# A change to a kernel

A Trainium2 kernel in raw Bass. Each change is traced through the code before it is run; then its result is given, and at the end why.

## The inputs

From the reference program:

~~~python
D_MODEL = 1024
BATCH = 1
SEQ = 512
DEPTH = 1
PLE_DIM = 256
RET_HEADS = 4
RET_QK_DIM = 128
RET_V_DIM = 256
RET_QK_WIDTH = RET_HEADS * RET_QK_DIM
RET_V_WIDTH = RET_HEADS * RET_V_DIM
RET_CHUNK = 128
ROPE_BASE = 10000.0
CONV_CH = D_MODEL
CONV_WIDTH = 31
N_EXPERTS = 32
TOP_K = 4
D_FF = D_MODEL
SWIGLU_LIMIT = 7.0
SWIGLU_ALPHA = 1.702
MOE_BLOCK = 128
EPS = 1e-6
IN_WIDTHS = (RET_QK_WIDTH, RET_QK_WIDTH, RET_V_WIDTH, RET_V_WIDTH, CONV_CH, CONV_CH, D_MODEL, D_MODEL)
IN_WIDTH = 2 * RET_QK_WIDTH + 2 * RET_V_WIDTH + 2 * CONV_CH + 2 * D_MODEL
kernel_name = "hybrid_retention_conformer_moe_block"
_drawn_inputs = setup_inputs
def setup_inputs(seed: int = 0) -> dict:
    key = jax.random.key(seed)
    ks = jax.random.split(key, 24)
    f32 = jnp.float32
    L, D = DEPTH, D_MODEL
    def nrm(k, shape, fan_in):
        return jax.random.normal(k, shape, f32) * (fan_in ** -0.5)
    def gain(k, shape):
        return 1.0 + 0.02 * jax.random.normal(k, shape, f32)
    def small(k, shape):
        return 0.01 * jax.random.normal(k, shape, f32)
    return {
        "x": jax.random.normal(ks[0], (BATCH, SEQ, D), f32),
        "p": jax.random.normal(ks[1], (DEPTH, BATCH, SEQ, PLE_DIM), f32),
        "g_mix": gain(ks[2], (L, D)),
        "w_in": nrm(ks[3], (L, D, IN_WIDTH), D),
        "ret_gn_w": gain(ks[4], (L, RET_V_WIDTH)),
        "w_ret_out": nrm(ks[5], (L, RET_V_WIDTH, D), RET_V_WIDTH),
        "w_dw": nrm(ks[6], (L, CONV_WIDTH, CONV_CH), CONV_WIDTH),
        "b_dw": small(ks[7], (L, CONV_CH)),
        "conv_ln_w": gain(ks[8], (L, CONV_CH)),
        "conv_ln_b": small(ks[9], (L, CONV_CH)),
        "w_conv_out": nrm(ks[10], (L, CONV_CH, D), CONV_CH),
        "b_conv_out": small(ks[11], (L, D)),
        "w_o": nrm(ks[12], (L, D, D), D),
        "g_ffn": gain(ks[13], (L, D)),
        "w_router": nrm(ks[14], (L, D, N_EXPERTS), D),
        "b_router": small(ks[15], (L, N_EXPERTS)),
        "w_gu": nrm(ks[16], (L, N_EXPERTS, D, 2 * D_FF), D),
        "b_gu": small(ks[17], (L, N_EXPERTS, 2 * D_FF)),
        "w_down": nrm(ks[18], (L, N_EXPERTS, D_FF, D), D_FF),
        "b_down": small(ks[19], (L, N_EXPERTS, D)),
        "g_ple": gain(ks[20], (L, D)),
        "w_ple_gate": nrm(ks[21], (L, D, D), D),
        "w_ple_proj": nrm(ks[22], (L, PLE_DIM, D), PLE_DIM),
        "g_final": gain(ks[23], (D,)),
    }
def setup_inputs(seed=0):
    import zlib
    import numpy as np
    out = dict(_drawn_inputs(seed))
    spreads = {}
    factors = {'ret_gn_w': 2.815,
     'conv_ln_b': 3.869,
     'b_gu': 8.0,
     'b_down': 8.0,
     'g_ple': 140.208,
     'g_final': 24.608,
     'b_dw': 3.156,
     'b_conv_out': 2.849}
    for name, (base, spread) in spreads.items():
        noise = np.random.default_rng([zlib.crc32(name.encode()), seed]).standard_normal(out[name].shape)
        drawn = base * np.exp(spread * noise) if base else spread * noise
        out[name] = __import__('jax').numpy.asarray(drawn.astype(out[name].dtype))
    for name, factor in factors.items():
        out[name] = (out[name] * factor).astype(out[name].dtype)
    return out
~~~

## The kernel

This version passes the check below. Parts that the changes do not touch are left out, as marked.

~~~python
from contextlib import ExitStack
import concourse.bass as bass
from concourse import mybir
from concourse.alu_op_type import AluOpType as ALU
F32 = mybir.dt.float32
F32R = mybir.dt.float32r
I32 = mybir.dt.int32
U32 = mybir.dt.uint32
ACT = mybir.ActivationFunctionType
AX_X = mybir.AxisListType.X
P = 128
T = 512
D = 1024
TT = T // P
CT = D // P
NCOL = 512
HEADS, DK, DV = 4, 128, 256
HALF = DK // 2
TAPS = 31
NE, TOPK = 32, 4
FF = 1024
PLE = 256
LIMIT, ALPHA = 7.0, 1.702
EPS = 1e-6
CAP = 96
PASSES = -(-T // CAP)
EMPTY = 4096
SLOTS = 12
GU_SLOTS = 8
COL_Q, COL_K, COL_V, COL_G = 0, 512, 1024, 2048
COL_GLU_A, COL_GLU_B, COL_MRET, COL_MCONV = 3072, 4096, 5120, 6144
CH_GLU, CH_QK, CH_V, CH_G, CH_MC, CH_MR, CH_YR, CH_YC, CH_WO, CHUNKS = 0, 4, 6, 8, 10, 12, 14, 16, 18, 20
CHUNK_DECAY = [(1.0 - 2.0 ** (-5 - h)) ** P for h in range(HEADS)]
DVE_PAIRS, POOL_PAIRS = (0, 2, 3), (1,)
CONV_STEPS = {3: 6, 4: 5, 5: 6, 6: 5, 7: 6, 8: 6, 9: 5, 10: 6}
CONV_START = 6
TAP_ROWS = TAPS * CT // 2
PR_MIX, PR_GN, PR_BDW, PR_LNW, PR_LNB, PR_BCO, PR_FFN, PR_PLE = (8 * i for i in range(8))
class Chain:
    def __init__(self, eng, sem, base=0):
        self.eng, self.sem, self.base, self.n = eng, sem, base, 0
    def mark(self, ins):
        ins.then_inc(self.sem, 1)
        self.n += 1
        return self.n
    def wait(self, n):
        self.eng.wait_ge(self.sem, self.base + n)
    def link(self, ins):
        self.wait(self.mark(ins))
def build_layer(nc, t):
    with ExitStack() as ctx:
        base = -(-nc.sbuf_base // 64) * 64
        def at(name, kb, shape, dt=F32):
            return nc.alloc_sbuf_tensor_at(name, shape, dt, offset=base + int(kb * 1024))
        def sem(name):
            return ctx.enter_context(nc.semaphore(name))
        bank = [ctx.enter_context(nc.psum_tensor(f"bank{i}", [P, 512], F32)) for i in range(8)]
        x = at("x", 0, [P, TT, D])
        ident = at("ident", 16, [P, P])
        par = at("par", 16.5, [P, 64])
        wdw = at("wdw", 16.75, [P, 2, TAP_ROWS])
        bexp = at("bexp", 17.75, [P, NE, 16])
        w_rout = at("w_rout", 20.75, [P, CT, NE])
        b_rout = at("b_rout", 21.75, [P, NE])
# ... lines 65 to 76 left out
        dk_col, eps = cst[:, 160:164], cst[:, 164:165]
        tok_tab = at("tok_tab", 23.8125, [P, NE + 1], U32)
        asg_tab = at("asg_tab", 23.96875, [P, NE + 1], U32)
        idx_g = at("idx_g", 24.125, [P, 1], U32)
        idx_s = at("idx_s", 24.15625, [P, 1], U32)
        M = 24.1875
        raw = [at(f"raw{s}", M + 4 * s, [P, 2, NCOL]) for s in range(4)]
        whi = [at(f"whi{s}", M + 16 + 4 * s, [P, 2, NCOL], F32R) for s in range(4)]
        wlo = [at(f"wlo{s}", M + 32 + 4 * s, [P, 2, NCOL], F32R) for s in range(4)]
        h_hi = at("h_hi", M + 48, [P, CT, T], F32R)
        h_lo = at("h_lo", M + 64, [P, CT, T], F32R)
        cin = at("cin", M + 80, [P, CT, T + TAPS - 1])
        cv = at("cv", M + 97, [P, CT, T])
        q = at("q", M + 113, [P, TT, HEADS, 2, HALF])
        k = at("k", M + 121, [P, TT, HEADS, 2, HALF])
        v = at("v", M + 129, [P, TT, D])
        g = at("g", M + 145, [P, TT, D])
        xn = at("xn", M + 145, [P, TT, D])
        rows = at("rows", M + 113, [P, 3, P])
        brow = at("brow", M + 117, [NE, 2 * FF])
        R = M + 161
        rope = at("rope", R, [P, 4, TT, HALF])
        dmask = at("dmask", R + 4, [P, HEADS, P])
        dq = at("dq", R + 6, [P, HEADS, P])
        sgb = at("sgb", R + 8, [P, 4, T])
        gs = [at(f"gs{i}", R + 8 + 2 * i, [P, T]) for i in range(2)]
        rot_a = at("rot_a", R + 18, [P, HEADS, 2, HALF])
        rot_b = at("rot_b", R + 20, [P, HEADS, 2, HALF])
        rot_pa = at("rot_pa", R + 12, [P, HEADS, 2, HALF])
        rot_pb = at("rot_pb", R + 14, [P, HEADS, 2, HALF])
        tapped = at("tapped", R + 16, [P, T])
        q_T = at("q_T", R + 8, [P, HEADS, P])
        qd_T = at("qd_T", R + 10, [P, HEADS, P])
        k_T = at("k_T", R + 12, [P, HEADS, P])
        s_T = at("s_T", R + 14, [P, HEADS, P])
        kd = at("kd", R + 16, [P, HEADS, DK])
        state = at("state", R + 18, [P, HEADS, DV])
        bn = at("bn", R + 22, [P, HEADS, 6])
        mv = small[:, 8:40].rearrange("p (t h a) -> p t h a", h=HEADS, a=2)
        sm_c = at("sm_c", M + 80, [P, CT, T])
        sm_r = at("sm_r", R + 4, [P, CT, T])
        r_hi = at("r_hi", M + 113, [P, CT, T], F32R)
        r_lo = at("r_lo", M + 129, [P, CT, T], F32R)
        c_hi = at("c_hi", M + 145, [P, CT, T], F32R)
        c_lo = at("c_lo", M + 97, [P, CT, T], F32R)
        sq = [at(f"sq{i}", R + 2 * i, [P, T]) for i in range(2)]
        lsum = at("lsum", R + 20, [P, T])
        lrs = at("lrs", R + 20, [P, T])
        lsg = [at(f"lsg{i}", R + 2 * i, [P, T]) for i in range(2)]
        mx_hi = at("mx_hi", M + 113, [P, CT, T], F32R)
        mx_lo = at("mx_lo", M + 129, [P, CT, T], F32R)
        xn2 = at("xn2", M + 32, [P, TT, D])
        f_T = at("f_T", M + 113, [P, CT, T])
        p_in = at("p_in", M, [P, TT, PLE])
        wpp = at("wpp", M + 8, [P, 2, D])
        p_T = at("p_T", M + 129, [P, 2, T])
        pp = at("pp", M + 16, [P, TT, D])
        lg = at("lg", R + 20, [P, TT, NE])
        msk = at("msk", R + 20.5, [P, TT, NE])
        top = at("top", R + 21, [P, TT, 8])
        topi = at("topi", R + 21.125, [P, TT, 8], U32)
# ... lines 138 to 167 left out
        hf_rows = nc.dram_tensor("hf_rows", (T, D), F32, kind="Internal").ap()
        y_rows = nc.dram_tensor("y_rows", (T * TOPK, D), F32, kind="Internal").ap()
# ... lines 170 to 186 left out
        cv_ready = sem("cv_ready")
        cv_pool_ready = sem("cv_pool_ready")
        ls_ready = sem("ls_ready")
        ln_mean = sem("ln_mean")
# ... lines 191 to 200 left out
        q_ready = sem("q_ready")
        k_ready = sem("k_ready")
        bexp_ready = sem("bexp_ready")
        bexp_done = sem("bexp_done")
# ... lines 205 to 207 left out
        qT_ready = sem("qT_ready")
# ... lines 209 to 282 left out
        pool_own = sem("pool_own")
        sp_waited = sem("sp_waited")
        pool_waited = sem("pool_waited")
        def tap(kk, ct):
            r = kk * CT + ct
            return wdw[:, r // TAP_ROWS, r % TAP_ROWS:r % TAP_ROWS + 1]
        def col(first, ct):
            return par[:, first + ct:first + ct + 1]
        def rotate(engine, own, dst, table, b, a, s, done, queue):
            if b:
                queue.wait_ge(done, b)
            cos, sin = (rope[:, table + i, b, :].unsqueeze(1).unsqueeze(1).to_broadcast([P, HEADS, 2, HALF])
                        for i in range(2))
            own.mark(engine.tensor_tensor(a[:], dst[:, b], cos, ALU.mult))
            own.link(engine.tensor_tensor(s[:], dst[:, b], sin, ALU.mult))
            own.mark(engine.tensor_tensor(dst[:, b, :, 0, :], a[:, :, 0, :], s[:, :, 1, :], ALU.subtract))
            engine.tensor_tensor(dst[:, b, :, 1, :], a[:, :, 1, :], s[:, :, 0, :], ALU.add).then_inc(done, 1)
        w_granules = lambda w: w.rearrange("(s k p) n -> s p k n", k=2, p=P)
        win_g, wret_g, wconv_g, wo_g, wpg_g = map(w_granules, (t.w_in, t.w_ret_out, t.w_conv_out, t.w_o, t.w_ple_gate))
        PAR_DMAS, TAB_DMAS = 11, 8
        K_TURNED = {(10, 3): 0, (12, 1): 2, (13, 0): 3}
        RET_TURNED = {(14, 1): (0, 1), (14, 2): (2, 3), (14, 3): (4, 5, 6, 7)}
        block = ctx.enter_context(nc.Block())
        @block.sync
        def _(sp):
# ... lines 308 to 310 left out
            def chunk(src, c, column):
                for s in range(4):
                    if not isinstance(c, int) or c > 0:
                        sp.wait_ge(lo_ready, 4 * (c - 1) + s + 1)
                    sp.dma_start(raw[s][:], src[s, :, :, bass.ds(column, NCOL)]).then_inc(raw_in[s], 16)
# ... lines 316 to 331 left out
            def load_slot(e, s):
                if s < GU_SLOTS:
                    src = gu_w[bass.ds(e, 1), s].rearrange("o p n -> (o p) n")
                    dst = wslot[s][:]
                else:
                    src = dn_w[bass.ds(e, 1), s - GU_SLOTS].rearrange("o p k n -> (o p) k n")
                    dst = wslot[s][:].rearrange("p (k n) -> p k n", k=2)
                sp.dma_start(dst, src).then_inc(w_in_s[s], 16)
            def load_expert(n, e):
                for s in range(SLOTS):
                    if s == 7:
                        sp.wait_ge(gu_done, 4 * n)
                    elif s == 11:
                        sp.wait_ge(y_done, 2 * n)
                    else:
                        sp.wait_ge(slot_used, 10 * (n - 1) + (s + 1 if s < 7 else s))
                    load_slot(e, s)
# ... lines 349 to 384 left out
            sp.wait_ge(out_sem, 16 * TT)
        def pe_chunk(pe, c, hi, lo, stationary, ready=None, after=None):
            for s in range(4):
                pe.wait_ge(lo_ready, 4 * c + s + 1)
# ... lines 389 to 407 left out
        def turn(pe, i, src, ct):
            if i >= 4:
                pe.wait_ge(turned_out, i - 3)
            for tt in range(TT):
                tr = nc.tensor.transpose(bank[4 + i % 4][:, tt * P:(tt + 1) * P],
                                         src[:, tt, ct * P:(ct + 1) * P], ident[:])
            tr.then_inc(turned, 1)
        @block.tensor
        def _(pe):
# ... lines 417 to 436 left out
            def turn_qk(j):
                if j == 0:
                    pe.wait_ge(q_ready, TT)
                    pe.wait_ge(k_ready, TT)
                    pe.wait_ge(bexp_ready, 1)
                else:
# ... lines 443 to 450 left out
            def scores(j):
                pe.wait_ge(qT_ready, j + 1)
                pe.wait_ge(kT_ready, j + 1)
                if j:
                    pe.wait_ge(state_ready, j)
                for h in range(HEADS):
                    mm = nc.tensor.matmul(bank[6][:, h * P:(h + 1) * P], k_T[:, h, :], q_T[:, h, :],
                                          start=True, stop=True)
                mm.then_inc(sc_done, 1)
# ... lines 460 to 475 left out
            def retention(c):
                def after(s):
                    if (c, s) in steps:
                        f, j = steps[c, s]
                        f(j)
                return after
            for c in range(CH_MC, CH_MR + 1):
                pe_chunk(pe, c, h_hi, h_lo, True, after=retention(c))
            def turn_ret(s):
                if s == 1:
                    pe.wait_ge(gated, 1)
                for ct in {0: (), 1: (0, 1), 2: (2, 3), 3: (4, 5, 6, 7)}[s]:
                    turn(pe, CT + ct, g, ct)
            pe_chunk(pe, CH_MR + 1, h_hi, h_lo, True, after=turn_ret)
            def layer_norm(c):
                def after(s):
                    if (c, s) == (CH_YR, 0):
                        pe.wait_ge(ls_ready, 1)
                        pe.wait_ge(turned_out, CT + 5)
                        nc.tensor.matmul(bank[4][:], ones[:], lsum[:], start=True, stop=True).then_inc(ln_mean, 1)
                    if (c, s) == (CH_YR, 3):
                        for ct in range(CT):
                            pe.wait_ge(ln_sq, ct + 1)
                            nc.tensor.matmul(bank[5][:], ones[:], sq[ct % 2][:], start=(ct == 0),
                                             stop=(ct == CT - 1)).then_inc(ln_sq_used, 1)
                return after
# ... lines 502 to 506 left out
            def mixed_ready(kt):
                pe.wait_ge(mix_lo, kt + 1)
# ... lines 509 to 519 left out
            for tt in range(TT):
                for ct in range(CT):
                    pe.wait_ge(turned_out, 2 * CT + ct + 1) if tt == 0 else None
                    mm = nc.tensor.matmul(bank[0][:, tt * NE:(tt + 1) * NE], f_T[:, ct, tt * P:(tt + 1) * P],
                                          w_rout[:, ct, :], start=(ct == 0), stop=(ct == CT - 1))
            mm.then_inc(lg_done, 1)
            def embed(tiles):
                for i in tiles:
                    tt, n2 = i // 2, i % 2
                    if i >= 2:
                        pe.wait_ge(pp_ready, i - 1)
                    for kt in range(2):
                        mm = nc.tensor.matmul(bank[2 + i % 2][:], p_T[:, kt, tt * P:(tt + 1) * P],
                                              wpp[:, kt, n2 * NCOL:(n2 + 1) * NCOL], start=(kt == 0), stop=(kt == 1))
                    mm.then_inc(pp_done, 1)
# ... lines 535 to 543 left out
            def turn_x(c):
                pe.wait_ge(gathered, 16 * (c + 1))
                for kt in range(CT):
                    tr = nc.tensor.transpose(bank[6 + kt // 4][:, (kt % 4) * CAP:(kt % 4 + 1) * CAP],
                                             xg[0:CAP, kt * P:(kt + 1) * P], ident[0:CAP, 0:CAP])
                    if kt % 4 == 3:
                        tr.then_inc(xt_done, 1)
            def expert(n, c):
                pe.wait_ge(xT_ready, 2 * c + 2)
                def gate_up(s, b):
                    for i in range(4):
                        mt = 2 * b + i % 2 + CT * (i // 2)
                        mm = nc.tensor.matmul(bank[b][:, i * CAP:(i + 1) * CAP], wslot[s][:, mt * P:(mt + 1) * P],
                                              x_T[:, s, :], start=(s == 0 and i == 0), stop=(s == GU_SLOTS - 1),
                                              skip_group_check=True)
                    return mm
# ... lines 560 to 587 left out
            def tables(m):
                pe.wait_ge(oh_ready, m + 1)
                for i in range(TT * TOPK):
                    mm = nc.tensor.matmul(bank[4][0:CAP, 0:2 * NE], oha[:, i // TOPK, i % TOPK, :],
                                          ohb[:, i // TOPK, i % TOPK].rearrange("p w e -> p (w e)"),
                                          start=(i == 0), stop=(i == TT * TOPK - 1))
                mm.then_inc(tab_done, 1)
            def pass_end(passes):
                pe.wait_ge(xT_ready, passes * 2 * (NE + 1))
                pe.wait_ge(yr_ready, passes * 2 * NE + 2)
# ... lines 598 to 624 left out
            def turn_tile(tt):
                pe.wait_ge(x2_ready, tt + 1)
                if tt >= 2:
                    pe.wait_ge(x_lo_ready, 2 * tt - 2)
                for ct in range(CT):
                    tr = nc.tensor.transpose(bank[4 + 2 * (tt % 2) + ct // 4][:, (ct % 4) * P:(ct % 4 + 1) * P],
                                             x[:, tt, ct * P:(ct + 1) * P], ident[:])
                    if ct % 4 == 3:
                        tr.then_inc(x_turned, 1)
# ... lines 634 to 655 left out
        def _(act):
            par_rows = [(t.g_mix, PR_MIX), (t.ret_gn_w, PR_GN), (t.b_dw, PR_BDW), (t.conv_ln_w, PR_LNW),
                        (t.conv_ln_b, PR_LNB), (t.b_conv_out, PR_BCO), (t.g_ffn, PR_FFN), (t.g_ple, PR_PLE)]
            for vec, first in par_rows:
                act.dma_start(rows[first:first + CT, 0, :], vec.rearrange("(c p) -> c p", p=P)).then_inc(par_in, 16)
            taps = t.w_dw.rearrange("k (c p) -> (k c) p", p=P)
            for i in range(2):
                act.dma_start(rows[0:TAP_ROWS, 1 + i, :], taps[i * TAP_ROWS:(i + 1) * TAP_ROWS]).then_inc(par_in, 16)
            act.dma_start(ident[:], t.ident).then_inc(par_in, 16)
            sq_chain = Chain(act, sq_own)
            def root_mean_squares(first, wait, out):
                for tt in range(TT):
                    wait(tt)
                    last = sq_chain.mark(nc.scalar.activation(out(tt), x[:, tt, :], ACT.Square,
                                                              accum_out=ss[:, first + tt:first + tt + 1]))
                act.wait_ge(eps_ready, 1)
                sq_chain.wait(last)
                group = ss[:, first:first + TT]
                nc.scalar.activation(group, group, ACT.Sqrt, bias=eps, scale=1.0 / D).then_inc(rms_ready, 1)
            root_mean_squares(0, lambda tt: act.wait_ge(x_in[tt], 16), lambda tt: xn[:, tt, :])
            def hi_part(c, s):
                act.wait_ge(raw_in[s], 16 * (c + 1))
                if c:
                    if s < 3:
                        act.wait_ge(gran_used, 3 * (c - 1) + s + 1)
                    else:
                        act.wait_ge(bank_done, 4 * c)
                nc.scalar.copy(whi[s][:], raw[s][:]).then_inc(hi_ready, 1)
            def turned_hi_part(i, hi, first, ct):
                act.wait_ge(turned, i + 1)
                nc.scalar.activation(hi[:, ct, :], bank[4 + i % 4][:], ACT.Copy,
                                     scale=col(first, ct)).then_inc(turned_hi, 1)
            def sigmoid_tile(c, b, out, done=bank_free):
                act.wait_ge(bank_done, 4 * c + b + 1)
                nc.scalar.activation(out, bank[b][:], ACT.Sigmoid).then_inc(done, 1)
            def k_turned(j):
                act.wait_ge(qkT_done, j + 1)
                nc.scalar.copy(k_T[:], bank[5][:].rearrange("p (h c) -> p h c", h=HEADS)).then_inc(kT_ready, 1)
            def evac(c):
                if c in (0, 2):
                    if c == 2:
                        act.wait_ge(bank_free, 8)
                    for b in range(4):
                        sigmoid_tile(c, b, sgb[:, b, :])
                elif c in (4, 5):
                    for b in range(4):
                        act.wait_ge(bank_done, 4 * c + b + 1)
                        nc.scalar.copy((q, k)[c - 4][:, b].rearrange("p h a r -> p (h a r)"),
                                       bank[b][:]).then_inc(bank_free, 1)
                elif c in (6, 7):
                    for b in range(4):
                        act.wait_ge(bank_done, 4 * c + b + 1)
                        nc.scalar.copy(v[:, b, (c - 6) * NCOL:(c - 5) * NCOL], bank[b][:]).then_inc(bank_free, 1)
                elif c in (8, 9):
                    for b in range(4):
                        if 4 * (c - 8) + b >= 2:
                            act.wait_ge(bank_free, 4 * c + b - 1)
                        sigmoid_tile(c, b, gs[b % 2][:], gs_ready)
                elif c in (10, 11):
                    if c == 10:
                        act.wait_ge(cv_ready, len(DVE_PAIRS))
                        act.wait_ge(cv_pool_ready, len(POOL_PAIRS))
                    for b in range(4):
                        sigmoid_tile(c, b, sm_c[:, 4 * (c - 10) + b, :])
                elif c in (12, 13):
                    if c == 12:
                        act.wait_ge(out_used, TT)
                    for b in range(4):
                        sigmoid_tile(c, b, sm_r[:, 4 * (c - 12) + b, :])
                elif c in (16, 17):
                    for b in range(4):
                        i = 4 * (c - 16) + b
                        act.wait_ge(mix_ready, i + 1)
                        nc.scalar.copy(mx_hi[:, i, :], sm_c[:, i, :]).then_inc(mix_hi, 1)
            hi_part(0, 0)
            act.wait_ge(par_ready, 1)
            for ct in range(CT):
                turned_hi_part(ct, h_hi, PR_MIX, ct)
            for s in range(1, 4):
                hi_part(0, s)
            for c in range(1, CHUNKS):
                for s in range(4):
                    if s == 3:
                        evac(c - 1)
                        if c == 11:
                            k_turned(1)
                    hi_part(c, s)
                    if (c, s) in K_TURNED:
                        k_turned(K_TURNED[c, s])
                    for ct in RET_TURNED.get((c, s), ()):
                        turned_hi_part(CT + ct, r_hi, PR_GN, ct)
                if c == 13:
                    act.wait_ge(out_used, TT)
                    nc.scalar.activation(mv[:, :, :, 1], mv[:, :, :, 1], ACT.Sqrt, bias=eps).then_inc(dev_ready, 1)
                if c == 14:
                    for ct in range(CT):
                        act.wait_ge(ln_cent, ct + 1)
                        if ct >= 2:
                            act.wait_ge(ln_sq_used, ct - 1)
                        nc.scalar.square(sq[ct % 2][:], cv[:, ct, :]).then_inc(ln_sq, 1)
                if c == 15:
                    act.wait_ge(ln_sq_used, CT)
                    nc.scalar.activation(lrs[:], bank[5][:], ACT.Sqrt, bias=eps, scale=1.0 / D).then_inc(ln_dev, 1)
                    for ct in range(CT + 1):
                        if ct < CT:
                            act.wait_ge(ln_z, ct + 1)
                            if ct >= 2:
                                act.wait_ge(ln_val, ct - 1)
                            nc.scalar.activation(lsg[ct % 2][:], cv[:, ct, :], ACT.Sigmoid).then_inc(ln_sig, 1)
                        if ct:
                            act.wait_ge(ln_val, ct)
                            nc.scalar.copy(c_hi[:, ct - 1, :], cv[:, ct - 1, :]).then_inc(ln_hi, 1)
            for ct in range(CT):
                i = 2 * CT + ct
# ... lines 770 to 773 left out
            def embedded(tiles):
                for i in tiles:
                    act.wait_ge(pp_done, i + 1)
                    nc.scalar.copy(pp[:, i // 2, (i % 2) * NCOL:(i % 2 + 1) * NCOL],
                                   bank[2 + i % 2][:]).then_inc(pp_ready, 1)
# ... lines 779 to 785 left out
            def expert(n):
# ... lines 787 to 789 left out
                for i in range(5):
# ... lines 791 to 794 left out
                    if i >= 1:
                        act.wait_ge(act_ready, 4 * n + i + 2)
                        pair = slice(2 * i - 2, 2 * i)
                        nc.scalar.copy(act_hi[:, pair, :], act_T[:, pair, :]).then_inc(act_hi_ready, 1)
                act.wait_ge(rows_left, n + 1)
                for j in range(2):
# ... lines 801 to 817 left out
            def square(tt, first):
                sq_chain.link(nc.scalar.activation(sq_out[:], x[:, tt, :], ACT.Square,
                                                   accum_out=ss[:, first + tt:first + tt + 1]))
            def rms(first, last):
                nc.scalar.activation(ss[:, first:last], ss[:, first:last], ACT.Sqrt, bias=eps,
                                     scale=1.0 / D).then_inc(rms_ready, 1)
# ... lines 824 to 832 left out
                for n2 in range(2):
                    i = 2 * tt + n2
                    if i >= 2:
                        act.wait_ge(x3_ready, i - 1)
                    act.wait_ge(pg_done, i + 1)
                    nc.scalar.activation(gate[n2][:], bank[2 * (tt % 2) + n2][:], ACT.Sigmoid,
                                         scale=ss[:, tt:tt + 1]).then_inc(gate_ready, 1)
                if tt:
                    act.wait_ge(x3_ready, 2 * tt)
                    square(tt - 1, TT)
                if tt == TT - 2:
                    rms(TT, 2 * TT - 2)
            act.wait_ge(x3_ready, 2 * TT)
            square(TT - 1, TT)
            rms(2 * TT - 2, 2 * TT)
        @block.gpsimd
        def _(pool):
            nc.gpsimd.memset(ones[:], 1.0).then_inc(pad_done, 1)
            nc.gpsimd.memset(cin[:, :, 0:TAPS - 1], 0.0).then_inc(pad_done, 1)
            nc.gpsimd.memset(tok_tab[:, NE:NE + 1], EMPTY).then_inc(pad_done, 1)
            nc.gpsimd.memset(eps, EPS).then_inc(eps_ready, 1)
            pool.dma_start(brow[:], t.b_gu).then_inc(tab_in, 16)
            pool.dma_start(cst[:, 0:164], t.cst[:, 0:164]).then_inc(tab_in, 16)
            pool.dma_start(tri[:], t.tri).then_inc(tab_in, 16)
            pool.dma_start(rope[:], t.rope.rearrange("p (a t h) -> p a t h", a=4, t=TT)).then_inc(tab_in, 16)
            pool.dma_start(dmask[:], t.dmask.rearrange("p (h c) -> p h c", h=HEADS)).then_inc(tab_in, 16)
            pool.dma_start(dq[:], t.dq.rearrange("p (h c) -> p h c", h=HEADS)).then_inc(tab_in, 16)
            pool.dma_start(w_rout[:], t.w_router.rearrange("(c p) e -> p c e", p=P)).then_inc(tab_in, 16)
            pool.dma_start(b_rout[:], t.b_router.partition_broadcast(P)).then_inc(tab_in, 16)
            own = Chain(pool, pool_own)
            def conv_pair(pair):
                for kk in range(TAPS):
                    for ct in (2 * pair, 2 * pair + 1):
                        if kk == 0:
                            ins = nc.gpsimd.tensor_scalar(cv[:, ct, :], cin[:, ct, 0:T], tap(0, ct),
                                                          col(PR_BDW, ct), ALU.mult, ALU.add)
                        else:
                            own.link(nc.gpsimd.tensor_scalar(tapped[:], cin[:, ct, kk:kk + T], tap(kk, ct), None,
                                                             ALU.mult))
                            ins = nc.gpsimd.tensor_tensor(cv[:, ct, :], cv[:, ct, :], tapped[:], ALU.add)
                        if kk == TAPS - 1 and ct % 2:
                            ins.then_inc(cv_pool_ready, 1)
                        else:
                            own.link(ins)
            pool.wait_ge(bank_free, 8)
            pool.wait_ge(pad_done, 2)
            conv_pair(POOL_PAIRS[0])
            for b in range(TT):
                pool.wait_ge(bank_free, 4 * (CH_QK + 1) + b + 1)
                rotate(nc.gpsimd, own, k, 2, b, rot_pa, rot_pb, k_ready, pool)
            pool.wait_ge(cv_ready, len(DVE_PAIRS))
            pool.wait_ge(cv_pool_ready, len(POOL_PAIRS))
            pool.wait_ge(out_used, TT)
            own.link(nc.gpsimd.tensor_tensor(lsum[:], cv[:, 0, :], cv[:, 1, :], ALU.add))
            for ct in range(2, CT - 1):
                own.link(nc.gpsimd.tensor_tensor(lsum[:], lsum[:], cv[:, ct, :], ALU.add))
            nc.gpsimd.tensor_tensor(lsum[:], lsum[:], cv[:, CT - 1, :], ALU.add).then_inc(ls_ready, 1)
            hf_t = hf_rows.rearrange("(t p) d -> t p d", p=P)
            pool.wait_ge(inv_ready, 1)
            for tt in range(TT):
                nc.gpsimd.tensor_scalar(xn2[:, tt, :], x[:, tt, :], ss[:, tt:tt + 1], None,
                                        ALU.mult).then_inc(xn2_own, 1)
                pool.wait_ge(xn2_own, tt + 1)
                pool.dma_start(hf_t[tt], xn2[:, tt, :]).then_inc(hf_out, 16)
            pool.wait_ge(rank_done, 1)
            nc.gpsimd.memset(xg[:], 0.0).then_inc(xg_zero, 1)
            pool.wait_ge(xg_zero, 1)
            pool.wait_ge(hf_out, 16 * TT)
            def wait_reg(sem, value):
                pool.wait_ge(sem, value)
                pool.sem_inc(pool_waited, 1)
            def gather(c, e):
                wait_reg(xt_done, 2 * c + 2)
                nc.gpsimd.tensor_copy(idx_g[0:CAP, :], tok_tab[0:CAP, bass.ds(e, 1)]).then_inc(idx_g_done, 1)
                wait_reg(idx_g_done, c + 1)
                nc.gpsimd.indirect_dma_start(
                    xg[0:CAP, :], None, hf_rows, bass.IndirectOffsetOnAxis(ap=idx_g[0:CAP, 0:1], axis=0),
                    bounds_check=T - 1, oob_is_err=False).then_inc(gathered, 16)
            def scatter(n, e):
                nc.gpsimd.tensor_copy(idx_s[0:CAP, :], asg_tab[0:CAP, bass.ds(e, 1)]).then_inc(idx_s_done, 1)
                wait_reg(idx_s_done, n + 1)
                wait_reg(yr_ready, 2 * n + 4)
                nc.gpsimd.indirect_dma_start(
                    y_rows, bass.IndirectOffsetOnAxis(ap=idx_s[0:CAP, 0:1], axis=0), yr[0:CAP, :], None,
                    bounds_check=T * TOPK - 1, oob_is_err=False).then_inc(scattered, 16)
                wait_reg(scattered, 16 * n + 16)
                pool.sem_inc(rows_left, 1)
            def one_pass(m):
                wait_reg(tab_ready, m + 1)
                gather(m * (NE + 1), 0)
                with pool.Fori(0, NE) as e:
                    gather(m * (NE + 1) + e + 1, e + 1)
                    scatter(m * NE + e, e)
                pool.sem_inc(pass_done, 1)
# ... lines 927 to 935 left out
        def _(dve):
# ... lines 937 to 941 left out
            V = nc.vector
            def inverse_rms(group, first, last):
                dve.wait_ge(rms_ready, group + 1)
                ins = V.reciprocal(ss[:, first:last], ss[:, first:last])
                own.mark(ins)
                own.wait(own.n)
            def lo_part(c, s):
                dve.wait_ge(hi_ready, 4 * c + s + 1)
                V.tensor_tensor(wlo[s][:], raw[s][:], whi[s][:].bitcast(F32), ALU.subtract).then_inc(lo_ready, 1)
            def turned_lo_part(i, hi_count, hi, lo, first, ct):
                dve.wait_ge(turned_hi, hi_count)
                V.scalar_tensor_tensor(lo[:, ct, :], bank[4 + i % 4][:], col(first, ct), hi[:, ct, :].bitcast(F32),
                                       ALU.mult, ALU.subtract).then_inc(turned_out, 1)
            inverse_rms(0, 0, TT)
            for tt in range(TT):
                V.tensor_scalar(xn[:, tt, :], x[:, tt, :], ss[:, tt:tt + 1], None, ALU.mult).then_inc(xn_ready, 1)
            dve.wait_ge(par_done, 1)
            V.tensor_copy(par[:], bank[4][:, 0:64])
# ... lines 960 to 967 left out
            last_tap = {}
            conv_steps = [(pair, kk, ct) for pair in DVE_PAIRS for kk in range(TAPS) for ct in (2 * pair, 2 * pair + 1)]
            assert 4 * sum(CONV_STEPS.values()) + CONV_START >= len(conv_steps)
            def conv(steps):
                for pair, kk, ct in steps:
                    if kk == 0 and ct % 2 == 0:
                        dve.wait_ge(bank_free, 8 if pair < 2 else 16)
                        dve.wait_ge(pad_done, 2)
                    if kk == 0:
                        ins = V.tensor_scalar(cv[:, ct, :], cin[:, ct, 0:T], tap(0, ct), col(PR_BDW, ct),
                                              ALU.mult, ALU.add)
                    else:
                        own.wait(last_tap[ct])
                        ins = V.scalar_tensor_tensor(cv[:, ct, :], cin[:, ct, kk:kk + T], tap(kk, ct),
                                                     cv[:, ct, :], ALU.mult, ALU.add)
                    if kk == TAPS - 1 and ct % 2:
                        ins.then_inc(cv_ready, 1)
                    else:
                        last_tap[ct] = own.mark(ins)
            def evac(c):
                for b in range(4):
                    def done():
                        dve.wait_ge(bank_done, 4 * c + b + 1)
                    if c in (1, 3):
                        done()
                        V.tensor_tensor(cin[:, 2 * (c - 1) + b, TAPS - 1:], bank[b][:], sgb[:, b, :],
                                        ALU.mult).then_inc(bank_free, 1)
                    elif c in (8, 9):
# ... lines 996 to 1002 left out
                    elif c in (16, 17):
                        i = 4 * (c - 16) + b
                        done()
                        V.scalar_tensor_tensor(sm_c[:, i, :], bank[b][:], col(PR_BCO, i), sm_c[:, i, :],
                                               ALU.add, ALU.mult).then_inc(bank_free, 1)
                    elif c in (18, 19):
                        done()
                        xs = x[:, b, (c - 18) * NCOL:(c - 17) * NCOL]
                        V.tensor_tensor(xs, bank[b][:], xs, ALU.add).then_inc(bank_free, 1)
                if c in (16, 17):
                    tiles = range(4 * (c - 16), 4 * (c - 16) + 4)
                    for i in tiles:
                        dve.wait_ge(bank_free, 4 * 16 + i + 1)
                        V.tensor_tensor(sm_c[:, i, :], sm_c[:, i, :], sm_r[:, i, :], ALU.add).then_inc(mix_ready, 1)
                    for i in tiles:
                        dve.wait_ge(mix_hi, i + 1)
                        V.tensor_tensor(mx_lo[:, i, :], sm_c[:, i, :], mx_hi[:, i, :].bitcast(F32),
                                        ALU.subtract).then_inc(mix_lo, 1)
            def turned_qk(j):
                dve.wait_ge(qkT_done, j + 1)
                src = bank[4][:].rearrange("p (h c) -> p h c", h=HEADS)
                V.tensor_copy(q_T[:], src)
                V.tensor_tensor(qd_T[:], src, dq[:], ALU.mult)
                V.tensor_tensor(kd[:], k[:, j].rearrange("p h a r -> p h (a r)"),
                                dk_col.unsqueeze(2).to_broadcast([P, HEADS, DK]), ALU.mult).then_inc(qT_ready, 1)
            def decay_scores(j):
                dve.wait_ge(sc_done, j + 1)
                V.tensor_tensor(s_T[:], bank[6][:].rearrange("p (h c) -> p h c", h=HEADS), dmask[:],
                                ALU.mult).then_inc(sT_ready, 1)
            def gate_outputs(j):
# ... lines 1033 to 1044 left out
                if j < TT - 1:
                    dve.wait_ge(st_done, j + 1)
                    for h in range(HEADS):
# ... lines 1048 to 1050 left out
                        else:
                            ins = V.scalar_tensor_tensor(state[:, h, :], state[:, h, :], CHUNK_DECAY[h], inc,
                                                         ALU.mult, ALU.add)
                    ins.then_inc(state_ready, 1)
            behind = {(10, 3): ((turned_qk, 0), (decay_scores, 0), (gate_outputs, 0)),
# ... lines 1056 to 1059 left out
            for c in range(1, CHUNKS):
# ... lines 1061 to 1076 left out
                if c == 13:
                    dve.wait_ge(dev_ready, 1)
                    own.link(V.reciprocal(mv[:, :, :, 1], mv[:, :, :, 1]))
                    for j in range(TT):
                        for h in range(HEADS):
                            gh = g[:, j, h * DV:(h + 1) * DV]
                            ins = V.tensor_scalar(gh, gh, mv[:, j, h, 1:2], None, ALU.mult)
                    ins.then_inc(gated, 1)
                if c == 14:
                    dve.wait_ge(ln_mean, 1)
                    for ct in range(CT):
                        V.scalar_tensor_tensor(cv[:, ct, :], bank[4][:], -1.0 / D, cv[:, ct, :],
                                               ALU.mult, ALU.add).then_inc(ln_cent, 1)
                if c == 15:
                    dve.wait_ge(ln_dev, 1)
                    own.link(V.reciprocal(lrs[:], lrs[:]))
                    for i in range(CT + 2):
                        if i < CT:
                            own.link(V.tensor_tensor(cv[:, i, :], cv[:, i, :], lrs[:], ALU.mult))
                            V.tensor_scalar(cv[:, i, :], cv[:, i, :], col(PR_LNW, i), col(PR_LNB, i),
                                            ALU.mult, ALU.add).then_inc(ln_z, 1)
                        if 1 <= i <= CT:
                            dve.wait_ge(ln_sig, i)
                            V.tensor_tensor(cv[:, i - 1, :], cv[:, i - 1, :], lsg[(i - 1) % 2][:],
                                            ALU.mult).then_inc(ln_val, 1)
                        if i >= 2:
                            dve.wait_ge(ln_hi, i - 1)
                            V.tensor_tensor(c_lo[:, i - 2, :], cv[:, i - 2, :], c_hi[:, i - 2, :].bitcast(F32),
                                            ALU.subtract).then_inc(c_ready, 1)
            evac(CHUNKS - 1)
# ... lines 1107 to 1121 left out
            own.link(ins)
            V.tensor_scalar(nmax, top[:, :, 0], -1.0, None, ALU.mult).then_inc(lg_ready, 1)
            own.link(V.tensor_copy(topf[:], topi[:, :, 0:TOPK]))
            hot = [P, TT, TOPK, NE]
            own.link(V.tensor_tensor(oh[:], iota_e.unsqueeze(1).unsqueeze(1).to_broadcast(hot),
                                     topf[:].unsqueeze(3).to_broadcast(hot), ALU.is_equal))
            V.tensor_reduce(msk[:], oh[:].rearrange("p t k e -> p t e k"), AX_X, ALU.add).then_inc(msk_ready, 1)
            for w in range(2):
                V.tensor_tensor(ohb[:, :, :, w, :], oh[:], ids[:, w].unsqueeze(3).to_broadcast(hot), ALU.mult)
# ... lines 1131 to 1135 left out
            def slot_tables(m, chain):
                caps = [P, TT * TOPK, CAP]
                V.tensor_tensor(oha[:].rearrange("p t k c -> p (t k) c"), iota_cap.unsqueeze(1).to_broadcast(caps),
                                rank.rearrange("p t k -> p (t k)").unsqueeze(2).to_broadcast(caps),
                                ALU.is_equal).then_inc(oh_ready, 1)
                dve.wait_ge(oh_ready, m + 1)
                chain.link(V.tensor_scalar(rank, rank, -float(CAP), None, ALU.add))
                dve.wait_ge(tab_done, m + 1)
                V.tensor_scalar(tok_tab[0:CAP, 0:NE], bank[4][0:CAP, NE:2 * NE], float(EMPTY), None, ALU.add)
                V.tensor_scalar(asg_tab[0:CAP, 0:NE], bank[4][0:CAP, 0:NE], float(EMPTY), None,
                                ALU.add).then_inc(tab_ready, 1)
            slot_tables(0, own)
            dve.wait_ge(exp_ready, TT)
# ... lines 1149 to 1151 left out
            def turned_x(c, j):
                dve.wait_ge(xt_done, 2 * c + j + 3)
                V.tensor_tensor(x_T[:, 4 * j:4 * j + 4, :], bank[6 + j][:, 0:4 * CAP].rearrange("p (k c) -> p k c", c=CAP),
                                par[:, PR_FFN + 4 * j:PR_FFN + 4 * j + 4].unsqueeze(2).to_broadcast([P, 4, CAP]),
                                ALU.mult).then_inc(xT_ready, 1)
            LINKS = 12
            def split_down(n, r):
                dve.wait_ge(dn_hi_ready, 4 * n + r + 1)
                V.tensor_tensor(dn_lo[r][:], wslot[GU_SLOTS + r][:], dn_hi[r][:].bitcast(F32),
                                ALU.subtract).then_inc(dn_lo_ready, 1)
            def expert(n, c, e):
# ... lines 1163 to 1166 left out
                for i in range(5):
                    if i < 4:
# ... lines 1169 to 1176 left out
                        chain.link(ins)
                        V.tensor_scalar(zb[:], zb[:], LIMIT, None, ALU.min).then_inc(z_ready, 1)
                        dve.wait_ge(z_ready, 4 * n + i + 1)
                        chain.link(V.tensor_scalar(zb[:, 1], zb[:, 1], -LIMIT, 1.0, ALU.max, ALU.add))
# ... lines 1181 to 1195 left out
            own.link(V.tensor_tensor(prod[:], oh[:], wtop.unsqueeze(3).to_broadcast(hot), ALU.mult))
            V.tensor_reduce(wexp[:], prod[:].rearrange("p t k e -> p t e k"), AX_X, ALU.add).then_inc(wexp_ready, 1)
            with dve.Fori(0, NE) as e:
                expert(e, e, e)
# ... lines 1200 to 1212 left out
            def split_gate(kt):
                s, kk = kt // 2, kt % 2
                dve.wait_ge(pg_hi_ready, kt + 1)
                V.scalar_tensor_tensor(pg_lo[s][:, kk, :], pg_raw[s][:, kk, :], col(PR_PLE, kt),
                                       pg_hi[s][:, kk, :].bitcast(F32), ALU.mult, ALU.subtract).then_inc(pg_lo_ready, 1)
            def split_x(tt, j):
                dve.wait_ge(x_hi_ready, 2 * tt + j + 1)
                V.tensor_tensor(x_lo[:, tt, 4 * j:4 * j + 4, :], bank[4 + 2 * (tt % 2) + j][:]
                                .rearrange("p (c t) -> p c t", t=P), x_hi[:, tt, 4 * j:4 * j + 4, :].bitcast(F32),
                                ALU.subtract).then_inc(x_lo_ready, 1)
            def finish(group, first, last):
                inverse_rms(group, TT + first, TT + last)
                for tt in range(first, last):
                    V.scalar_tensor_tensor(x[:, tt, :], x[:, tt, :], ss[:, TT + tt:TT + tt + 1], g_fin[:],
                                           ALU.mult, ALU.mult).then_inc(fin_ready, 1)
# ... lines 1228 to 1248 left out
            for tt in range(TT):
                for n2 in range(2):
# ... lines 1251 to 1255 left out
                    dve.wait_ge(gate_used, i + 1)
                    V.tensor_tensor(xs, xs, gate[n2][:], ALU.add).then_inc(x3_ready, 1)
                if tt == TT - 2:
                    dve.wait_ge(g_fin_in, 16)
# ... lines 1260 to 1285 left out
_INS = ["x", "p", "g_mix", "w_in", "ret_gn_w", "w_ret_out", "w_dw", "b_dw", "conv_ln_w", "conv_ln_b", "w_conv_out",
        "b_conv_out", "w_o", "g_ffn", "w_router", "b_router", "w_gu", "b_gu", "w_down", "b_down", "g_ple",
        "w_ple_gate", "w_ple_proj", "g_final"]
def kernel(**inputs):
# ... lines 1290 to 1295 left out
    for name in _INS:
# ... lines 1297 to 1304 left out
        views[name] = nc.dram_tensor("in_" + name, a.shape, F32, kind="ExternalInput").ap()
    for name, a in constants().items():
        arrays["const_" + name] = a
        views[name] = nc.dram_tensor("const_" + name, a.shape, F32, kind="ExternalInput").ap()
    views["out"] = nc.dram_tensor("out", (T, D), F32, kind="ExternalOutput").ap()
# ... lines 1310 to 1313 left out
~~~

## The check

Each version is built for the chip and then run in the instruction-level simulator with its race detector on. The run must end, and the outputs must be finite and agree with the reference within bounds. A version can fail by a data race, a semaphore race, a deadlock, NaN or inf, wrong values, a read of memory that it has not written, or a refusal by the build. The simulator fills memory that was never written with NaN and refuses most reads of bytes that still belong to an earlier tile.

## Change 1, to the kernel above

~~~diff
--- before.py
+++ after.py
@@ -31,7 +31,7 @@
 COL_GLU_A, COL_GLU_B, COL_MRET, COL_MCONV = 3072, 4096, 5120, 6144
 CH_GLU, CH_QK, CH_V, CH_G, CH_MC, CH_MR, CH_YR, CH_YC, CH_WO, CHUNKS = 0, 4, 6, 8, 10, 12, 14, 16, 18, 20
 CHUNK_DECAY = [(1.0 - 2.0 ** (-5 - h)) ** P for h in range(HEADS)]
-DVE_PAIRS, POOL_PAIRS = (0, 2, 3), (1,)
+DVE_PAIRS, POOL_PAIR = (0, 2, 3), 1
 CONV_STEPS = {3: 6, 4: 5, 5: 6, 6: 5, 7: 6, 8: 6, 9: 5, 10: 6}
 CONV_START = 6
 TAP_ROWS = TAPS * CT // 2
@@ -104,7 +104,7 @@
         rot_b = at("rot_b", R + 20, [P, HEADS, 2, HALF])
         rot_pa = at("rot_pa", R + 12, [P, HEADS, 2, HALF])
         rot_pb = at("rot_pb", R + 14, [P, HEADS, 2, HALF])
-        tapped = at("tapped", R + 16, [P, T])
+        tapped = [at("tapped0", R + 16, [P, T]), at("tapped1", R + 2, [P, T])]
         q_T = at("q_T", R + 8, [P, HEADS, P])
         qd_T = at("qd_T", R + 10, [P, HEADS, P])
         k_T = at("k_T", R + 12, [P, HEADS, P])
@@ -714,7 +714,7 @@
                 elif c in (10, 11):
                     if c == 10:
                         act.wait_ge(cv_ready, len(DVE_PAIRS))
-                        act.wait_ge(cv_pool_ready, len(POOL_PAIRS))
+                        act.wait_ge(cv_pool_ready, 1)
                     for b in range(4):
                         sigmoid_tile(c, b, sm_c[:, 4 * (c - 10) + b, :])
                 elif c in (12, 13):
@@ -860,28 +860,30 @@
             pool.dma_start(w_rout[:], t.w_router.rearrange("(c p) e -> p c e", p=P)).then_inc(tab_in, 16)
             pool.dma_start(b_rout[:], t.b_router.partition_broadcast(P)).then_inc(tab_in, 16)
             own = Chain(pool, pool_own)
-            def conv_pair(pair):
-                for kk in range(TAPS):
+            def conv_taps(pair, taps, product):
+                for kk in taps:
                     for ct in (2 * pair, 2 * pair + 1):
                         if kk == 0:
                             ins = nc.gpsimd.tensor_scalar(cv[:, ct, :], cin[:, ct, 0:T], tap(0, ct),
                                                           col(PR_BDW, ct), ALU.mult, ALU.add)
                         else:
-                            own.link(nc.gpsimd.tensor_scalar(tapped[:], cin[:, ct, kk:kk + T], tap(kk, ct), None,
+                            own.link(nc.gpsimd.tensor_scalar(product[:], cin[:, ct, kk:kk + T], tap(kk, ct), None,
                                                              ALU.mult))
-                            ins = nc.gpsimd.tensor_tensor(cv[:, ct, :], cv[:, ct, :], tapped[:], ALU.add)
+                            ins = nc.gpsimd.tensor_tensor(cv[:, ct, :], cv[:, ct, :], product[:], ALU.add)
                         if kk == TAPS - 1 and ct % 2:
                             ins.then_inc(cv_pool_ready, 1)
                         else:
                             own.link(ins)
             pool.wait_ge(bank_free, 8)
             pool.wait_ge(pad_done, 2)
-            conv_pair(POOL_PAIRS[0])
+            conv_taps(POOL_PAIR, range(0, TAPS // 2), tapped[0])
             for b in range(TT):
                 pool.wait_ge(bank_free, 4 * (CH_QK + 1) + b + 1)
                 rotate(nc.gpsimd, own, k, 2, b, rot_pa, rot_pb, k_ready, pool)
+            pool.wait_ge(k_ready, TT)
+            conv_taps(POOL_PAIR, range(TAPS // 2, TAPS), tapped[1])
             pool.wait_ge(cv_ready, len(DVE_PAIRS))
-            pool.wait_ge(cv_pool_ready, len(POOL_PAIRS))
+            pool.wait_ge(cv_pool_ready, 1)
             pool.wait_ge(out_used, TT)
             own.link(nc.gpsimd.tensor_tensor(lsum[:], cv[:, 0, :], cv[:, 1, :], ALU.add))
             for ct in range(2, CT - 1):
~~~

### Trace

1. Hunks in order.
 - Constants: `POOL_PAIRS = (1,)` becomes the integer `POOL_PAIR = 1`; `DVE_PAIRS` keeps its value.
 - Buffers: `tapped` becomes a list, `tapped0` at R+16 (as before) and `tapped1` at R+2, each [P, 512] fp32.
 - Scalar queue: `evac(10)` waits for `cv_pool_ready` at 1 instead of `len(POOL_PAIRS)`.
 - Pool queue: `conv_pair` becomes `conv_taps(pair, taps, product)`. It is called for taps 0..14 with `tapped[0]`, then the four k rotations run, then a wait on `k_ready` at TT, then taps 15..30 with `tapped[1]`. The later wait on `cv_pool_ready` uses 1.

2. Constants and names. `len((1,))` was 1, so both literal waits are unchanged. The printed uses of `POOL_PAIRS` and of `tapped` are all rewritten. A use in a left-out line cannot be ruled out there, but none shows. `product[:]` receives one tensor handle at each call, so the list is never sliced as a tensor.

3. What lies under `tapped1`? It covers 512 × 4 = 2048 bytes per partition, R+2 to R+4. `rope` at R is [P, 4, 4, 64] fp32, or 4096 bytes, R to R+4, and each first index takes 1024 bytes. So `tapped1` lies on `rope[:, 2]` and `rope[:, 3]`. `dmask` starts at R+4, so it is not touched, and neither is `sm_r` at R+4.

 Which reads need indices 2 and 3? `rotate(nc.gpsimd, own, k, 2, b, ...)` takes `table + i` with i in 0, 1, which is exactly 2 and 3. The q rotation's call is left out. If it takes the first two tables it reads R to R+2, and that matches the k call starting at 2. With four tables and k holding 2 and 3, this is the reading that the printed code supports.

4. Are the last k-table reads finished before the first write of `tapped1`? For b = 3, the cos multiply is marked and the sin multiply is linked: `own.link` waits for the count that includes both. Only then are the subtract and the add issued, and they read `rot_pa` and `rot_pb`, not `rope`. The add increments `k_ready`. Afterwards `pool.wait_ge(k_ready, TT)` waits for 4. The Trainium skill's GPSIMD page says consecutive Pool instructions are no barrier between Q7 cores, and asks for a semaphore wait. Here the linked waits supply it for both table reads. The rope DMA also precedes those reads, so a write after them follows the load too, provided the load was ordered with the reads; the unchanged rotation already needs that. No race on these bytes with the rotation.

5. Who writes R+2 to R+4 later? `sq[1]` and `lsg[1]` are both at R+2. `sq[1]` is written by the Scalar engine in the `c == 14` block. That queue first passes `evac(10)`, run at c = 11, s = 3, where it waits for `cv_pool_ready` at 1. That increment sits on kk = 30, ct = 3. The final read of `tapped[1]` is that same add, and the ct = 2 add at kk = 30 is linked before it. So every product read is complete before `sq[1]` is written. `lsg` at c = 15 follows on the same queue. Buffers declared in the left-out lines cannot be placed; no printed buffer other than these falls in the range.

6. Does `tapped[0]` clash with `kd`, at R+16? Its last read is the add at kk = 14, ct = 3. The tag condition `kk == TAPS - 1` is false there, so `own.link(ins)` waits for it. The rotations come after, and `turn_qk(0)` waits `k_ready` at TT before `turned_qk(0)` can write `kd`. A second half kept in `tapped[0]` would have met `kd`; the separate buffer removes that overlap. `sgb` ends at R+16 and `rot_a` starts at R+18, so neither touches it.

7. Do the taps come out whole? First call: `range(0, 15)`, 30 accumulator steps over ct = 2, 3; kk = 0 writes `cv` with the bias. Second call: `range(15, 31)`, first trip kk = 15 reads `cv[:, 2]` as left by kk = 14, linked. A middle trip, kk = 20, ct = 3: the product is linked, then the add, then linked before the next product overwrites the buffer. Last trip: kk = 30, ct = 2 links; ct = 3 increments `cv_pool_ready` once. Thirty-one taps, same order, same arithmetic. All operands are SBUF fp32 on Pool, with the same instruction forms as before, and tap columns are in `wdw`, unchanged.

8. Chain counting across the splice. The last conv step of the first call now adds one to `pool_own`, and `Chain.n` with it. Each rotation adds three: cos mark, sin link, subtract mark. The count that the subtract of b = 3 adds to `pool_own` is not waited for before the second call, yet the next `link` waits for a total that includes it, so no wait can be met by a different set of increments. `k_ready` is incremented by the four Pool adds, and the new wait needs all four. Neither semaphore acquires an additional incrementing engine.

9. Do the inputs survive the delay? `cin[:, 2]` and `cin[:, 3]` must live until tap 30. `cin` at M+80 is overlaid by `sm_c`, written by `sigmoid_tile` in `evac(10)`, after the waits on `cv_ready` at 3 and `cv_pool_ready` at 1. `cv` at M+97 is overlaid by `c_lo`, written only at c = 15. The Vector engine recentres `cv` at c = 14 after `ln_mean`, which needs `ls_ready`, which Pool raises after its `cv_pool_ready` wait. Pair 1 is not in `DVE_PAIRS`, so no other writer meets it. The delay is covered.

10. Can the new order stall? Pool's rotations wait for `bank_free` at 25 to 28, counts from chunks up to 6. Those releases precede the Scalar queue's `evac(10)`, the first printed wait on `cv_pool_ready`. Chunk evacuations 4 to 6 do not need the convolution of pair 1. After the rotations, the second half needs only `k_ready`, which Pool itself has raised, plus its own chain. PE's `turn_qk(0)` needs `k_ready`, now raised earlier in Pool's stream rather than later. Then Pool waits for `cv_ready` and `out_used`, as before. The body of `gate_outputs` is partly left out, but the Pool work placed ahead of it waits on nothing from it. No cycle is seen.

11. `rot_pa` and `rot_pb` at R+12 to R+16 overlap `sgb`; the rotations still wait for 25 releases, and the `sgb` reads in `evac(3)` come with the first 16. They are not used by the second convolution half, so `k_T` and `s_T` may be written there while it runs.

12. Weighing. The riskiest new access is the write of `tapped[1]` on the k half of `rope`; it is closed by the sin `own.link` in `rotate` together with `pool.wait_ge(k_ready, TT)`, and at its other end by `act.wait_ge(cv_pool_ready, 1)` ahead of `sq[1]`. The remaining doubt is the left-out q rotation call and unseen buffers at R+2. No fault was found, so the forecast is a pass with unchanged arithmetic.

Verdict before the run: it passes the check (chance of passing: 90 in 100).

### Result

The version passed the check.

## Why change 1 passed

A near version failed with a data race:

~~~text
RaceCondition: Single-core race (core 0)
WRITE(kd_103) without proper synchronization with prior op READ(tapped_98) which is Pool instruction #147, but this WRITE is only synchronized with Pool instructions through #91.
Prior Instruction I-4464 :  PL TensorTensor wait:S[pool_own]>=125 out=[dt.float32@cv_80_set+1536:[[4096, 128], [1, 512]]] in=[dt.float32@cv_80_set+1536:[[4096, 128], [1, 512]], dt.float32@tapped_98_set:[[512, 128], [1, 512]]] op=AluOpType.add  update:S[pool_own]++1
[cut]
~~~

From that version to this one:

~~~diff
--- before.py
+++ after.py
@@ -105,5 +105,5 @@
         rot_pa = at("rot_pa", R + 12, [P, HEADS, 2, HALF])
         rot_pb = at("rot_pb", R + 14, [P, HEADS, 2, HALF])
-        tapped = at("tapped", R + 16, [P, T])
+        tapped = [at("tapped0", R + 16, [P, T]), at("tapped1", R + 2, [P, T])]
         q_T = at("q_T", R + 8, [P, HEADS, P])
         qd_T = at("qd_T", R + 10, [P, HEADS, P])
@@ -861,5 +861,5 @@
             pool.dma_start(b_rout[:], t.b_router.partition_broadcast(P)).then_inc(tab_in, 16)
             own = Chain(pool, pool_own)
-            def conv_taps(pair, taps):
+            def conv_taps(pair, taps, product):
                 for kk in taps:
                     for ct in (2 * pair, 2 * pair + 1):
@@ -868,7 +868,7 @@
                                                           col(PR_BDW, ct), ALU.mult, ALU.add)
                         else:
-                            own.link(nc.gpsimd.tensor_scalar(tapped[:], cin[:, ct, kk:kk + T], tap(kk, ct), None,
+                            own.link(nc.gpsimd.tensor_scalar(product[:], cin[:, ct, kk:kk + T], tap(kk, ct), None,
                                                              ALU.mult))
-                            ins = nc.gpsimd.tensor_tensor(cv[:, ct, :], cv[:, ct, :], tapped[:], ALU.add)
+                            ins = nc.gpsimd.tensor_tensor(cv[:, ct, :], cv[:, ct, :], product[:], ALU.add)
                         if kk == TAPS - 1 and ct % 2:
                             ins.then_inc(cv_pool_ready, 1)
@@ -877,9 +877,10 @@
             pool.wait_ge(bank_free, 8)
             pool.wait_ge(pad_done, 2)
-            conv_taps(POOL_PAIR, range(0, TAPS // 2))
+            conv_taps(POOL_PAIR, range(0, TAPS // 2), tapped[0])
             for b in range(TT):
                 pool.wait_ge(bank_free, 4 * (CH_QK + 1) + b + 1)
                 rotate(nc.gpsimd, own, k, 2, b, rot_pa, rot_pb, k_ready, pool)
-            conv_taps(POOL_PAIR, range(TAPS // 2, TAPS))
+            pool.wait_ge(k_ready, TT)
+            conv_taps(POOL_PAIR, range(TAPS // 2, TAPS), tapped[1])
             pool.wait_ge(cv_ready, len(DVE_PAIRS))
             pool.wait_ge(cv_pool_ready, 1)
~~~

The split lets the second half of pair 1's taps run after the k rotations, when `turned_qk(0)` may already write `kd` at R+16, the bytes of the old `tapped`. The Vector engine's write follows `k_ready` through PE's `pe.wait_ge(k_ready, TT)` and `qkT_done`, which says nothing of Pool work issued after the rotations. The near version kept one `tapped` there for both calls. Its message names that pair: `WRITE(kd_103)` against the read of `tapped_98` by Pool instruction #147, with the write synchronized only through #91.

This version gives the second call `tapped[1]` at R+2, on the k half of `rope` (indices 2 and 3). Those bytes are free because `rotate` closes the sin multiply with `own.link`, whose count includes the cos multiply, before the last subtract and add. `tapped[0]` is finished before the rotations: its last add at kk = 14 is linked. At the other end, `act.wait_ge(cv_pool_ready, 1)` in `evac(10)` precedes the writes of `sq[1]`, also at R+2. The added `pool.wait_ge(k_ready, TT)` also orders the last rotation add before the new product. The deciding rule, that a wait orders only what its increments cover, comes from the code and the message.

That the table reads alone would pass without the `k_ready` wait is not run.

On a chip. No chip run of this version is shown, and a pass in the simulator leaves that open.

The trace in hindsight. The forecast was right. Step 6 decided it: it saw that a second half kept in `tapped[0]` "would have met `kd`", which is the near version's message; steps 3 to 5 close the new bytes at both ends.

Steps 10 and 11 miscount. Step 10 puts the rotations' waits at `bank_free` 25 to 28, from chunks up to 6, and step 11 says 25 releases. With `CH_QK` equal to 4, `4 * (CH_QK + 1) + b + 1` is 21 to 24, the releases of chunks 0 to 5. Their conclusions stand: 21 is still past the 16 releases of chunks 0 to 3, and all of them precede `evac(10)`. Step 10's remark that `k_ready` is raised earlier in Pool's stream holds, since 15 taps rather than 31 precede the rotations.

Step 3 rested on a left-out q rotation call and step 5 on unseen buffers; the pass settles for the simulator that neither conflicts at R+2. Step 10 leaned partly on left-out `gate_outputs`; the run ended, so that doubt is settled too.

To carry over. When Pool work is moved behind the signal that lets another engine reuse its scratch bytes, check that the moved half's scratch is not overlaid by what that signal releases, and check both the last reader before and the first writer after on any new bytes.
